# A change to a kernel

A Trainium2 kernel in Tile. Each change is traced through the code before it is run; then its result is given, and at the end why.

## The inputs

From the reference program:

~~~python
D_MODEL = 1024
BATCH = 1
SEQ = 256
DEPTH = 2
GRID_W = 64
CTX_LEN = 256
ATT_HEADS = 8
ATT_KV_HEADS = 2
ATT_HEAD_DIM = 64
ATT_GROUP = ATT_HEADS // ATT_KV_HEADS
WINDOW = 128
ATT_BLOCK = 128
ATT_SPAN = ATT_BLOCK + 2 * WINDOW
ROPE_THETA = 10000.0
ML_HEADS = 4
ML_QK_DIM = 64
ML_V_DIM = 128
ML_CHUNK = 64
ML_CONV = 5
GATE_CAP = 15.0
ATT_WIDTH = ATT_HEADS * ATT_HEAD_DIM
ATT_KV_WIDTH = ATT_KV_HEADS * ATT_HEAD_DIM
ML_QK_WIDTH = ML_HEADS * ML_QK_DIM
ML_WIDTH = ML_HEADS * ML_V_DIM
ML_GATES = 4 * ML_HEADS
MIX_WIDTH = ATT_WIDTH + ML_WIDTH
SPLIT_SIZES = (ATT_WIDTH, ATT_KV_WIDTH, ATT_KV_WIDTH, ML_QK_WIDTH, ML_QK_WIDTH, ML_WIDTH, ML_WIDTH, ML_GATES)
IN_WIDTH = ATT_WIDTH + 2 * ATT_KV_WIDTH + 2 * ML_QK_WIDTH + 2 * ML_WIDTH + ML_GATES
FFN_DIM = 2816
N_EXPERTS = 8
TOP_K = 2
EPS = 1e-6
HEAD_DIM = 64
N_MIX_HEADS = D_MODEL // HEAD_DIM
CONV_WIDTH = D_MODEL // 4
CONV_GROUPS = CONV_WIDTH // HEAD_DIM
RET_HEADS = (N_MIX_HEADS - CONV_GROUPS) // 2
def setup_inputs(seed=0):
    out = dict(first_inputs(seed))
    for name, value in second_inputs(seed + 1).items():
        if name != "x":
            out[name + "_2"] = value
    return out
def setup_inputs(seed=0):
    import zlib
    import numpy as np
    out = dict(_drawn_inputs(seed))
    spreads = {}
    factors = {'norm1_g': 3.488,
     'norm2_g': 3.143,
     'conv_b': 7.092,
     'attn_sink': 8.0,
     'g_att': 5.706,
     'g_ml': 7.583,
     'b_router': 8.0,
     'rel_bias_2': 5.198}
    for name, (base, spread) in spreads.items():
        noise = np.random.default_rng([zlib.crc32(name.encode()), seed]).standard_normal(out[name].shape)
        drawn = base * np.exp(spread * noise) if base else spread * noise
        out[name] = jnp.asarray(drawn.astype(out[name].dtype))
    for name, factor in factors.items():
        out[name] = (out[name] * factor).astype(out[name].dtype)
    return out
~~~

## The kernel

This version passes the check below. Parts that the changes do not touch are left out, as marked.

~~~python
from contextlib import ExitStack, contextmanager
import numpy as np
import concourse.bass as bass
import concourse.tile as tile
from concourse import mybir
from concourse.bass import ds
from concourse._compat import with_exitstack
F32 = mybir.dt.float32
F32R = mybir.dt.float32r
BF = mybir.dt.bfloat16
I32 = mybir.dt.int32
U32 = mybir.dt.uint32
AF = mybir.ActivationFunctionType
ALU = mybir.AluOpType
AX = mybir.AxisListType.X
PSUM = bass.MemoryType.PSUM
D = 1024
KC = 8
S = 256
T = 512
FF = 2816
NFC = FF // 128
NEG = -1.0e30
# ... lines 24 to 29 stand in the diff
            ("ln1_g_2", 16), ("ln1_b_2", 16), ("ln2_g_2", 16), ("ln2_b_2", 16),
            ("conv_w_2", 12), ("ffn_conv_w_2", 132)]
VEC = {}
_o = 0
for _n, _r in VEC_ROWS:
    VEC[_n] = _o
    _o += _r
NV = _o
CBLOB = {}
_o = 0
for _n, _w in [("ident", 128), ("UO", 256), ("OL", 256), ("MF", 256), ("MB", 256), ("rope_p", 128),
# ... lines 41 to 52 left out
def constants():
# ... lines 54 to 68 left out
    P = np.zeros((128, 128), f)
# ... lines 70 to 90 left out
    P = np.zeros((128, 128), f)
# ... lines 92 to 105 left out
    dec = np.zeros((128, 6, S), f)
# ... lines 107 to 115 left out
    buck = np.where(n < 16, n, np.minimum(large, 31))
# ... lines 117 to 145 left out
        for c0 in (768, 2304):
# ... lines 147 to 160 left out
    for k0, n, cols in piece_list(name):
# ... lines 162 to 167 left out
    for k0, n, cols in piece_list(name):
# ... lines 169 to 174 left out
def tile_kernel(ctx, tc, A, out, dbg=None, stop=None, mark=lambda s: None):
    nc = tc.nc
    V, SC, PE, GP = nc.vector, nc.scalar, nc.tensor, nc.gpsimd
# ... lines 178 to 181 left out
    cst = ctx.enter_context(tc.tile_pool(name="cst", bufs=1))
    ring = ctx.enter_context(tc.tile_pool(name="ring", bufs=1))
    ps = ctx.enter_context(tc.tile_pool(name="ps", bufs=1, space=PSUM))
    dram = ctx.enter_context(tc.tile_pool(name="dr", bufs=1, space=bass.MemoryType.DRAM))
    NB = {"A": 2, "S": 3, "T": 2, "P": 1}
    turn = [0]
    def bank(tag="A"):
        return ps.tile([128, 512], F32, name="bk" + tag, tag=tag, bufs=NB[tag])
    def bank2():
        turn[0] += 1
        return bank("ASS"[turn[0] % 3])
    xT = cst.tile([128, KC, T], F32, name="xT")
    vec = cst.tile([128, NV], F32, name="vec")
    cb = cst.tile([128, NCB], F32, name="cb")
    nc.scalar.dma_start(vec, A["vecs"])
    nc.scalar.dma_start(cb[:, :NC1], A["consts"][:, :NC1])
    def C(n, lo=0, hi=None):
        o, w = CBLOB[n]
        return cb[:, o + lo:o + (w if hi is None else hi)]
    def vcol(n, j, k=1):
        return vec[:, VEC[n] + j:VEC[n] + j + k]
# ... lines 203 to 210 stand in the diff
    seq = {"raw": 0, "hl": 0}
    def slot(kind, dt):
        which = 1 if kind == "raw" else 2
        turn = seq[kind] % sum(r[which] for r in rings)
        seq[kind] += 1
        for r in rings:
            if turn < r[which]:
                return r[0].tile([128, 2048 if kind == "raw" else 1024], dt, name=kind, tag=kind, bufs=r[which])
            turn -= r[which]
    def load(name, i, layer=None):
# ... lines 221 to 225 left out
        nc.sync.dma_start(raw[:, :n * w], bass.AP(tensor=src.tensor, offset=src.offset + base,
# ... lines 227 to 231 left out
    def piece(name, i, layer=None):
        raw, n, w = ahead.pop((name, i, layer), None) or load(name, i, layer)
        g = -(-n // -(-n // (1024 // w)))
        H, L = [], []
        for k in range(0, n, g):
            m = min(g, n - k) * w
            hi, lo = slot("hl", F32R), slot("hl", F32R)
            r = raw[:, k * w:k * w + m]
            SC.copy(hi[:, :m], r)
            V.tensor_sub(lo[:, :m], r, hi[:, :m].bitcast(F32))
            for j in range(0, m, w):
                H.append(hi[:, j:j + w])
                L.append(lo[:, j:j + w])
        return H, L
    def mm3(o, wh, wl, xh, xl, start, stop):
        PE.matmul(o, wh, xh, start=start, stop=False)
        PE.matmul(o, wh, xl, start=False, stop=False)
        PE.matmul(o, wl, xh, start=False, stop=stop)
    def mm3t(o, th, tl, wh, wl, start, stop):
        PE.matmul(o, th, wh, start=start, stop=False)
        PE.matmul(o, th, wl, start=False, stop=False)
        PE.matmul(o, tl, wh, start=False, stop=stop)
    def hilo(hi, lo, src, scale=None):
        SC.copy(hi, src)
        V.tensor_sub(lo, src, hi.bitcast(F32))
    cur = {}
    def t2k(name, dt=F32):
        return cur["w"].tile([128, 512], dt, name=name, tag="t2k", bufs=cur["n2"])
    def t1k(name, dt=F32):
        return cur["w"].tile([128, 256], dt, name=name, tag="t1k", bufs=cur["n1"])
    def big(name, shape=(4, T), dt=F32R):
        return cur["b"].tile([128] + list(shape), dt, name=name, tag="big", bufs=cur["nb"])
    @contextmanager
    def phase(name, nb, n2, n1):
        with tc.tile_pool(name=name, bufs=1, reuse_waits="tile") as p:
# ... lines 267 to 278 left out
    V.tensor_add(sel, C("ident", 0, 2)[0:4], C("ident", 2, 4)[0:4])
# ... lines 280 to 315 left out
    def rstd_of(o, p, eps):
        t = rows("sq", o.shape[-1])
        SC.activation(o, p, AF.Abs_reciprocal_sqrt, bias=small[:, eps:eps + 1])
        V.scalar_tensor_tensor(t, p, EPS[eps], o, op0=ALU.add, op1=ALU.mult)
        V.scalar_tensor_tensor(t, t, -0.5, o, op0=ALU.mult, op1=ALU.mult)
        V.scalar_tensor_tensor(o, t, 1.5, o, op0=ALU.add, op1=ALU.mult)
    def rows(name, N):
        return ring.tile([128, 512], F32, name=name, tag=name, bufs=2 if name == "sq" else 1)[:, :N]
# ... lines 324 to 334 left out
    def adaln(N, a=None, b=None, full=None):
        xa, seen, P, acc = [], [], [], []
        def chunk(c):
            if a is not None and not xa:
                xa.extend([full[:, c, :] for c in range(KC)] if full is not None else big8("xa"))
            sq = rows("sq" if seen else "rstd", N)
# ... lines 341 to 357 left out
        def rest():
            r = factor()
            hi, lo = (None, None) if full is not None else act_pair()
            for c in range(KC):
                V.tensor_mul(xa[c][:, :N], xa[c][:, :N], r)
                for s, h in halves(N):
                    if full is not None:
                        SC.activation(xa[c][:, h], xa[c][:, h], AF.Identity, bias=b[:, c, s:s + 1])
                        continue
                    SC.activation(hi[c][:, h], xa[c][:, h], AF.Identity, bias=b[:, c, s:s + 1])
                    V.scalar_tensor_tensor(lo[c][:, h], xa[c][:, h], b[:, c, s:s + 1], hi[c][:, h].bitcast(F32),
                                           op0=ALU.add, op1=ALU.subtract)
            return hi, lo
        return chunk, factor, rest
    def residual(l, c, p, N, j):
        for s in range(N // S):
            V.scalar_tensor_tensor(xT[:, c, s * S:(s + 1) * S], p[:, s * S:(s + 1) * S], mod[l][:, j + c, s:s + 1],
                                   xT[:, c, s * S:(s + 1) * S], op0=ALU.mult, op1=ALU.add)
    def gemm_fm(wh, wl, j, hi, lo, t0, N, p=None, start=True, stop=True, k0=0):
        if p is None:
            p = bank()[:, :N]
        n = len(wh)
        for kc in range(n):
# ... lines 381 to 386 stand in the diff
        if True:
            vtok = mx.tile([128, 4, 128], F32, name="vtok")
            gsm = mx.tile([128, 4, 16], F32, name="gsm")
            bg = mx.tile([128, 16], F32, name="bg")
            GP.dma_start(bg, bass.AP(tensor=A["b_gates"].tensor, offset=A["b_gates"].offset + 16 * l, ap=[[0, 128], [1, 16]]))
            snk = mx.tile([128, 8], F32, name="snk")
            GP.dma_start(snk, bass.AP(tensor=A["attn_sink"].tensor, offset=A["attn_sink"].offset + 8 * l, ap=[[0, 128], [1, 8]]))
            vm = mx.tile([128, 4, 4, 129], F32, name="vm")
            V.memset(vm[:, :, :, 128:129], 1.0)
            cin = [mx.tile([128, 2, 260], F32, name=f"cin{i}") for i in range(2)]
# ... lines 397 to 399 left out
            qk = big("qk", (4, 2, S), F32)
# ... lines 401 to 405 left out
            def tmpm(tag, w=512, bufs=2, dt=F32):
                return mx.tile([128, w], dt, name=tag, tag=tag, bufs=bufs)
            mark(f"mix{l}.w_in")
            def pieces(*ids):
                ws = [piece("w_in", i, l) for i in ids]
                return sum((w[0] for w in ws), []), sum((w[1] for w in ws), [])
            w = pieces(0, 1)
            pv = [bank(t)[:, :328] for t in "SSSP"]
# ... lines 414 to 426 left out
            def gates():
# ... lines 428 to 432 left out
                fl = mx.tile([128, 4, 2, 4], F32, name="fl")
# ... lines 434 to 444 left out
                for st in range(2):
                    c0, c1 = 2 * st, 2 * st + 1
                    p = bank("T")
                    pv = p[:, :16].rearrange("p (t d h) -> p t d h", t=2, d=2)
# ... lines 449 to 570 left out
                    def turned():
                        pt = bank("T")
                        for k in range(nk):
                            PE.transpose(pt[:, k * 128:(k + 1) * 128], hold["P"][:, k * 128:(k + 1) * 128], ident)
                        PT = hold["PT"] = t2k("PT")
                        (SC.copy if g or i % 2 else V.tensor_copy)(PT[:, :NK], pt[:, :NK])
# ... lines 577 to 617 left out
            def rope(dst, src):
                p = bank("T")
                PE.matmul(p[:, :S], C("rope_p"), src, start=True, stop=True)
                t2 = t1k("rp2")
# ... lines 622 to 646 left out
            mark(f"mix{l}.conv")
            w = pieces(4)
            for j in range(2):
                conv_chunk(2 + j, gemm_fm(*w, j, hi, lo, 0, T), (0, 1))
            wh, wl = piece("w_in", 5, l)
            p = gemm_fm(wh, wl, 0, hi, lo, 0, T)
            kf = t2k("kf")
            SC.copy(kf, p)
            rope(kf[:, :S], kf[:, :S])
            for g in range(2):
                b = slice(64 * g, 64 * g + 64)
                o = slice(64 - 64 * g, 128 - 64 * g)
                SC.copy(K1[g][b, :], kf[b, :])
                V.tensor_sub(K2[g][b, :], kf[b, :], K1[g][b, :].bitcast(F32))
                SC.copy(K1[g][o, :], kf[b, :])
                V.tensor_sub(K2[g][o, :], kf[b, :], K1[g][b, :].bitcast(F32))
# ... lines 663 to 689 stand in the diff
            for f in job((6,), [lambda w, j=j: queries(Q[0], j, w) for j in range(2)], 2)[1:]:
                f()
            w = pieces(7)
            for j in range(2):
                conv_chunk(j, gemm_fm(*w, j, hi, lo, 0, NX), (0,) if last else (0, 1))
            gates()
            units = [u for st in sts for u in attend(0, Q[0], st)]
            jv = job((2, 3), [lambda w, t=t: values(t, w) for t in range(4)], 1.4)
            Q[1] = big("qst")
            jq = job((8,), [lambda w, j=j: queries(Q[1], j, w) for j in range(2)], NX // 256)
            mods = [mod_piece(*todo.pop(0)) for _ in range(FE[l])]
            run(units, [jv] + mods[0:3] + [jq] + mods[3:6])
            mods = mods[6:]
            mh, ml = act_pair()
            def finish(st, ml_part):
                tt = slice(2 * st, 2 * st + 2)
# ... lines 706 to 721 left out
                def turn(c):
                    p = bank("T")
                    for t in range(2):
                        src = att if c < 4 else hml
                        PE.transpose(p[:, t * 128:(t + 1) * 128], src[:, 2 * st + t, (c % 4) * 128:(c % 4 + 1) * 128], ident)
                    if c < 4:
                        z, g = p[:, :S], vcol("g_att", 4 * l + c)
                    else:
                        z, g = t1k("zz"), gh[:, 4 * l + c - 4:4 * l + c - 3]
                        V.scalar_tensor_tensor(z, om[:, c - 4, cols], 1.0, p[:, :S], op0=ALU.add, op1=ALU.mult)
                    SC.activation(mh[c][:, cols], z, AF.Copy, scale=g)
                    V.scalar_tensor_tensor(ml[c][:, cols], z, g, mh[c][:, cols].bitcast(F32), op0=ALU.mult, op1=ALU.subtract)
                c0 = 4 if ml_part else 0
# ... lines 735 to 739 left out
            units, early, late = [], [], []
# ... lines 741 to 780 left out
        chunk, factor, _ = adaln(T)
# ... lines 782 to 790 left out
        hi, lo = act_pair()
# ... lines 792 to 801 left out
        def after(c):
            if not nxt:
                nxt.extend(adaln(T, *mod_scale(0, 2, "norm2_g")))
            nxt[0](c)
# ... lines 806 to 811 left out
        hi, lo = nxt[2]()
        for k0, n in ((0, 8), (8, 8), (16, 6)):
# ... lines 814 to 852 left out
        hi, lo = nxt[2]()
        nxt = []
        def after(c):
            if not nxt:
                nxt.extend(adaln(S, *mod_scale(1, 2, "norm2_g"), xT[:, :, S:]))
            nxt[0](c)
# ... lines 859 to 864 left out
    with phase("moe", 0, 3, 0) as mp:
# ... lines 866 to 878 left out
        GP.dma_start(br, bass.AP(tensor=A["b_router"].tensor, offset=A["b_router"].offset, ap=[[0, 128], [1, 8]]))
# ... lines 880 to 893 left out
            w2 = rp.tile([128, 2], F32, name="w2", bufs=2)
# ... lines 895 to 967 left out
        for e in range(8):
# ... lines 969 to 974 left out
            ws = mp.tile([128, 1], F32, name="ws", bufs=2)
# ... lines 976 to 982 left out
            for i in range(11):
                p = bank()
                for k in range(2):
                    wh, wl = piece("exp_w13", 2 * i + k, e)
# ... lines 987 to 993 left out
                pt = bank("T")
# ... lines 995 to 1003 left out
            for i in range(11):
                if i == IGA and j == 1 and e < 7:
                    nx = gather(e + 1)
                wh, wl = piece("exp_w2", i, e)
# ... lines 1008 to 1012 left out
            yh = mp.tile([128, D], F32R, name="yh")
            yl = mp.tile([128, D], F32R, name="yl")
            for q in range(2):
                sl = slice(q * 512, (q + 1) * 512)
                SC.activation(yh[:, sl], yb[q], AF.Copy, scale=ws)
                V.scalar_tensor_tensor(yl[:, sl], yb[q], ws, yh[:, sl].bitcast(F32), op0=ALU.mult, op1=ALU.subtract)
            back = (e, yh, yl, OT)
        scatter(*back)
        mark("moe.end")
        rings.pop()
        mpx.close()
        dump("accY", accY)
    dump("x4", xT)
    if stop == "moe":
        return
    mark("b2.pre")
# ... lines 1029 to 1036 stand in the diff
    def pair8():
        hi = b2.tile([128, KC, S], F32R, name="ph", tag="ph", bufs=2)
        lo = b2.tile([128, KC, S], F32R, name="pl", tag="pl", bufs=2)
        return [hi[:, c, :] for c in range(KC)], [lo[:, c, :] for c in range(KC)]
    X = [xT[:, c, :S] for c in range(KC)]
    hi, lo = pair8()
    r = nxt[1]()
    for c in range(KC):
        SC.activation(X[c], X[c], AF.Copy, scale=vcol("final_g", c))
    for c in range(KC):
        V.tensor_mul(X[c], X[c], r)
        hilo(hi[c], lo[c], X[c])
    dump("xsb", xT)
    def position_bias():
# ... lines 1051 to 1274 stand in the diff
                for q in range(3):
                    wh, wl = piece("w_down_2", 3 * c + q, l)
                    n = len(wh)
                    for j in range(2):
# ... lines 1279 to 1299 stand in the diff
    e1 = ds(ev, 1)
    def tile_of(tag, shape, bufs=1):
        return mp.tile([128] + list(shape), F32, name="o" + tag, tag=tag, bufs=bufs)
    col = tile_of("ocol", (2, 3))
    for t in range(2):
        V.tensor_copy(col[:, t, 0:1], rank[:, t, e1])
        V.tensor_copy(col[:, t, 1:2], sel8[:, t, e1])
        V.tensor_copy(col[:, t, 2:3], cmb[:, t, e1])
        V.tensor_scalar(col[:, t, 0:1], col[:, t, 0:1], -128.0, None, op0=ALU.add)
    O = tile_of("O", (2, 128))
    for t in range(2):
        V.tensor_scalar(O[:, t, :], C("iota"), col[:, t, 0:1], col[:, t, 1:2], op0=ALU.is_equal, op1=ALU.mult)
    ws = tile_of("ws", (1,), 2)
# ... lines 1313 to 1339 left out
    for i in range(11):
        pp = bank()
# ... lines 1342 to 1348 left out
        pt = bank("T")
# ... lines 1350 to 1403 left out
~~~

## The check

Each version is built for the chip and then run in the instruction-level simulator with its race detector on. The run must end, and the outputs must be finite and agree with the reference within bounds. A version can fail by a data race, a semaphore race, a deadlock, NaN or inf, wrong values, a read of memory that it has not written, or a refusal by the build. The simulator fills memory that was never written with NaN and refuses most reads of bytes that still belong to an earlier tile. Tile gives a tile its slot at its first write; tiles of one tag take their slots in the order in which the code first writes them, while other ready work may be reordered; a deadlock over slots is found when the kernel is built.

## Change 1, to the kernel above

~~~diff
--- before.py
+++ after.py
@@ -24,6 +24,7 @@
 ALPHA = (2.0 * 2) ** 0.25
 EPS = (1e-6, 1e-5)
 NPRE, R2, ISC, IGA = 6, (3, 3), 2, 3
+NT1 = 8
 FB, FC, FD, FE = 2, 2, (0, 1, 1, 1, 1, 1, 1, 1, 1, 1, 1), (12, 10)
 VEC_ROWS = [("c", 8), ("c_ctx", 8), ("norm1_g", 16), ("norm2_g", 16), ("final_g", 8), ("b_mod", 96),
             ("conv_w", 40), ("conv_b", 8), ("g_att", 8), ("g_ml", 8),
@@ -203,8 +204,8 @@
     ident = C("ident")
     ones = C("UO", 128)
     small = cst.tile([128, 8], F32, name="small")
-    for i, e in enumerate(EPS):
-        V.memset(small[:, i:i + 1], e)
+    for i, e in enumerate(EPS + (4 * EPS[1],)):
+        V.memset(small[:, (0, 1, 3)[i]:(0, 1, 3)[i] + 1], e)
     V.memset(small[:, 2:3], 1.0)
     eps6, eps5, one1 = small[:, 0:1], small[:, 1:2], small[:, 2:3]
     rings = [(ring, 3, 8)]
@@ -381,6 +382,29 @@
             mm3(p, wh[kc][:, j * 128:(j + 1) * 128], wl[kc][:, j * 128:(j + 1) * 128],
                 hi[k0 + kc][:, t0:t0 + N], lo[k0 + kc][:, t0:t0 + N], start and kc == 0, stop and kc == n - 1)
         return p
+    def runner():
+        flight = []
+        def run(units, jobs):
+            flat = []
+            for i, jb in enumerate(jobs):
+                if i == 0:
+                    flat.append((0, jb[1]))
+                for k, f in enumerate(jb[2:]):
+                    flat.append((jb[0], f))
+                    if k == 0 and i + 1 < len(jobs):
+                        flat.append((0, jobs[i + 1][1]))
+            total = sum(c for c, _ in flat)
+            done = 0
+            for k, u in enumerate(units):
+                flight.append(u)
+                for d in range(min(3, len(flight))):
+                    if flight[-1 - d][d]:
+                        flight[-1 - d][d]()
+                while flat and (flat[0][0] == 0 or done * len(units) < (k + 1) * total):
+                    c, f = flat.pop(0)
+                    done += c
+                    f()
+        return run
     def token_mixing(l, last, hi, lo, after):
         NX = S if last else T
         mx = cur["b"]
@@ -663,27 +687,7 @@
             def job(ids, fs, cost):
                 w = []
                 return [cost, lambda: w.extend(pieces(*ids))] + [lambda f=f: f(w) for f in fs]
-            flight = []
-            def run(units, jobs):
-                flat = []
-                for i, jb in enumerate(jobs):
-                    if i == 0:
-                        flat.append((0, jb[1]))
-                    for k, f in enumerate(jb[2:]):
-                        flat.append((jb[0], f))
-                        if k == 0 and i + 1 < len(jobs):
-                            flat.append((0, jobs[i + 1][1]))
-                total = sum(c for c, _ in flat)
-                done = 0
-                for k, u in enumerate(units):
-                    flight.append(u)
-                    for d in range(min(3, len(flight))):
-                        if flight[-1 - d][d]:
-                            flight[-1 - d][d]()
-                    while flat and (flat[0][0] == 0 or done * len(units) < (k + 1) * total):
-                        c, f = flat.pop(0)
-                        done += c
-                        f()
+            run = runner()
             mark(f"mix{l}.att0")
             sts = (0,) if last else (1, 0)
             Q = [big("qst"), None]
@@ -1029,8 +1033,8 @@
     b2 = ctx.enter_context(tc.tile_pool(name="b2", bufs=1))
     cb2 = b2.tile([128, NCB2], F32, name="cb2")
     GP.dma_start(cb2, A["consts2"])
-    bias = b2.tile([128, 6, S], F32, name="bias")
-    cur.update(b=b2, w=b2, nb=4, n2=4, n1=6)
+    bias = b2.tile([128, 6, 384], F32, name="bias")
+    cur.update(b=b2, w=b2, nb=4, n2=6, n1=NT1)
     def C2(n):
         o, w = CBLOB2[n]
         return cb2[:, o:o + w]
@@ -1051,224 +1055,340 @@
         rbt = b2.tile([33, 6], F32, name="rbt")
         V.memset(rbt, NEG)
         GP.dma_start(rbt[0:32, :], A["rel_bias_2"])
-        p = bank("T")
-        PE.matmul(p[0:6, :384], rbt, C2("buck")[0:33, :], start=True, stop=True)
-        u = b2.tile([6, 384], F32, name="u")
-        V.tensor_copy(u, p[0:6, :384])
-        ud = dram.tile([6, 384], F32, name="ud")
-        nc.sync.dma_start(ud, u)
-        for h in range(6):
-            hk = t2k("hk")
-            nc.sync.dma_start(hk[:, :256], bass.AP(tensor=ud.tensor, offset=ud.offset + 384 * h, ap=[[1, 128], [1, 256]]))
+        hk = b2.tile([128, 6, 256], F32, name="hk")
+        def rows_of():
             p = bank("T")
-            PE.matmul(p[:, :256], C2("anti"), hk[:, :256], start=True, stop=True)
-            V.tensor_copy(bias[:, h, :], p[:, :256])
-    def layernorm(l, which):
+            PE.matmul(p[0:6, :384], rbt, C2("buck")[0:33, :], start=True, stop=True)
+            u = b2.tile([6, 384], F32, name="u")
+            V.tensor_copy(u, p[0:6, :384])
+            ud = dram.tile([6, 384], F32, name="ud")
+            nc.sync.dma_start(ud, u)
+            nc.sync.dma_start(hk, bass.AP(tensor=ud.tensor, offset=ud.offset, ap=[[1, 128], [384, 6], [1, 256]]))
+        def spread(h):
+            p = bank("T")
+            PE.matmul(p[:, :256], C2("anti"), hk[:, h, :], start=True, stop=True)
+            V.tensor_copy(bias[:, h, 128:384], p[:, :256])
+            SC.copy(bias[:, h, 0:128], p[:, 128:256])
+        return rows_of, spread
+    def layernorm(l, which, final=False):
         g, b = f"ln{which}_g_2", f"ln{which}_b_2"
-        hi, lo = pair8()
-        p = bank("T")
-        for c in range(KC):
-            PE.matmul(p[:, :S], ones, X[c], start=c == 0, stop=c == KC - 1)
-        mu = t1k("mu")
-        SC.activation(mu, p[:, :S], AF.Copy, scale=1.0 / D)
-        p = bank("T")
-        for c in range(KC):
-            V.tensor_sub(X[c], X[c], mu)
-            sq = t1k("sq")
+        sh, s1, s2 = [b2.tile([128, S], F32, name=n) for n in ("lnsh", "lns1", "lns2")]
+        pp = []
+        def squares(c):
+            sq = t1k("sq") if c else s2
             SC.activation(sq, X[c], AF.Square, scale=1.0 / 32.0)
-            PE.matmul(p[:, :S], ones, sq, start=c == 0, stop=c == KC - 1)
-        r = t1k("rstd")
-        rstd_of(r, p[:, :S], 1)
-        for c in range(KC):
-            V.tensor_mul(X[c], X[c], r)
-            V.tensor_scalar(X[c], X[c], vcol(g, 8 * l + c), vcol(b, 8 * l + c), op0=ALU.mult, op1=ALU.add)
-            hilo(hi[c], lo[c], X[c])
-        return hi, lo
-    def chunks(i, l, hi, lo):
-        wh, wl = piece("w_in_2", i, l)
-        p = bank2()
-        out = []
-        for j in range(wh[0].shape[1] // 128):
-            out.append(gemm_fm(wh, wl, j, hi, lo, 0, S, p[:, j * S:(j + 1) * S]))
-        return out
-    def mixer(l, hi, lo):
-        with tc.tile_pool(name=f"hm{l}", bufs=1) as mx:
-            def tok3(i):
-                t3 = mx.tile([128, 2, 384], F32, name=f"tok{i}")
-                P2 = [bank2()[:, :384] for _ in range(2)]
-                k0 = 0
-                for q in range(2):
-                    wh, wl = piece("w_in_2", i + q, l)
-                    n = len(wh)
-                    for t in range(2):
-                        for kc in range(n):
-                            mm3t(P2[t], hi[k0 + kc][:, t * 128:(t + 1) * 128], lo[k0 + kc][:, t * 128:(t + 1) * 128],
-                                 wh[kc], wl[kc], q == 0 and kc == 0, q == 1 and kc == n - 1)
-                    k0 += n
-                for t in range(2):
+            return sq
+        def add_up(c):
+            sq = squares(c)
+            if c == 1:
+                V.tensor_add(s1, X[0], X[1])
+            if c > 1:
+                V.tensor_add(s1, s1, X[c])
+            if c:
+                V.tensor_add(s2, s2, sq)
+        def chunk(c, p):
+            if c == 2:
+                ps_ = bank("T")
+                PE.matmul(ps_[:, :S], ones, s1, start=True, stop=True)
+                SC.activation(sh, ps_[:, :S], AF.Copy, scale=1.0 / 256.0)
+                for k in range(KC):
+                    if k < 2:
+                        V.tensor_sub(X[k], X[k], sh)
+                    else:
+                        V.scalar_tensor_tensor(X[k], X[k], ALPHA, sh, op0=ALU.mult, op1=ALU.subtract)
+                    if k == 3:
+                        V.tensor_add(X[c], X[c], p)
+                for k in range(3):
+                    add_up(k)
+                return
+            if c < 2:
+                V.scalar_tensor_tensor(X[c], X[c], ALPHA, p, op0=ALU.mult, op1=ALU.add)
+                if c == 1:
+                    V.tensor_add(s1, X[0], X[1])
+                return
+            V.tensor_add(X[c], X[c], p)
+            if c < KC - 2:
+                return add_up(c)
+            if c == KC - 2:
+                pp.append(bank("T"))
+                PE.matmul(pp[0][:, :S], ones, s1, start=True, stop=False)
+                PE.matmul(pp[0][:, S:2 * S], ones, s2, start=True, stop=False)
+            sq = squares(c)
+            PE.matmul(pp[0][:, :S], ones, X[c], start=False, stop=c == KC - 1)
+            PE.matmul(pp[0][:, S:2 * S], ones, sq, start=False, stop=c == KC - 1)
+        def rest():
+            hi, lo = (None, None) if final else pair8()
+            mu, r = t1k("mu"), t1k("rstd")
+            m2, v = t1k("m2"), t1k("var")
+            SC.activation(m2, pp[0][:, :S], AF.Square, scale=1.0 / D)
+            SC.activation(mu, pp[0][:, :S], AF.Copy, scale=1.0 / D)
+            V.tensor_sub(v, pp[0][:, S:2 * S], m2)
+            V.tensor_sub(X[0], X[0], mu)
+            rstd_of(r, v, 1)
+            for c in range(KC):
+                if c:
+                    V.tensor_sub(X[c], X[c], mu)
+                V.tensor_mul(X[c], X[c], r)
+                gc, bc = vcol(g, 8 * l + c), vcol(b, 8 * l + c)
+                if not final:
+                    SC.activation(hi[c], X[c], AF.Identity, scale=gc, bias=bc)
+                if final and c % 2:
+                    V.tensor_scalar(X[c], X[c], gc, bc, op0=ALU.mult, op1=ALU.add)
+                    nc.sync.dma_start(out[:, c - 1:c + 1, :], xT[:, c - 1:c + 1, :S])
+                else:
+                    SC.activation(X[c], X[c], AF.Identity, scale=gc, bias=bc)
+                if not final:
+                    V.tensor_sub(lo[c], X[c], hi[c].bitcast(F32))
+            return hi, lo
+        return chunk, rest
+    def mixer(l, hi, lo, after):
+        with tc.tile_pool(name=f"hm{l}", bufs=1, reuse_waits="tile") as mx:
+            def pieces(*ids):
+                ws = [piece("w_in_2", i, l) for i in ids]
+                return sum((w[0] for w in ws), []), sum((w[1] for w in ws), [])
+            def tok(P2, t3, w, k, t):
+                for kc in k:
+                    mm3t(P2[t], hi[kc][:, t * 128:(t + 1) * 128], lo[kc][:, t * 128:(t + 1) * 128],
+                         w[0][kc], w[1][kc], kc == 0, kc == KC - 1)
+                if kc == KC - 1:
                     SC.copy(t3[:, t, :], P2[t])
-                return t3
-            rv = tok3(0)
+            def tile3(name, shape=(3, S)):
+                return mx.tile([128] + list(shape), F32, name=name)
+            rv, mv = tile3("rv", (2, 384)), tile3("mv", (2, 384))
+            qr, kr, qm, km, rg = [tile3(n) for n in ("qr", "kr", "qm", "km", "rg")]
+            yt, ym = tile3("yt", (2, 384)), tile3("ym", (2, 384))
+            cc, cx, cy = tile3("cc", (2, S)), tile3("cx", (2, S + 2)), tile3("cy", (2, S))
+            V.memset(cx[:, :, 0:2], 0.0)
             mh, ml = pair8()
-            qr = mx.tile([128, 3, S], F32, name="qr")
-            kr = mx.tile([128, 3, S], F32, name="kr")
-            for i in range(3):
-                for j, p in enumerate(chunks(4 + i, l, hi, lo)):
-                    dst, j = ((qr, 0), (qr, 1), (qr, 2), (kr, 0), (kr, 1), (kr, 2))[2 * i + j]
+            pend = []
+            def flush():
+                while pend:
+                    pend.pop(0)()
+            def gemm(f):
+                P = []
+                def step(w, j):
+                    if j == 0:
+                        P.append(bank())
+                    p = gemm_fm(*w, j, hi, lo, 0, S, P[0][:, j * S:(j + 1) * S])
+                    flush()
+                    f(j, p)
+                return step
+            def job(i, f, n=2):
+                w = []
+                st = gemm(f)
+                return [1, lambda: w.extend(pieces(i))] + [lambda j=j: st(w, j) for j in range(n)]
+            def rotated(dst):
+                def f(j, p):
+                    t, k = dst[j]
                     s = t1k("rs")
                     SC.copy(s, p)
-                    pr = bank("T")
-                    PE.matmul(pr[:, :S], C2("rot_p"), s, start=True, stop=True)
-                    t2 = t1k("r2")
-                    V.tensor_mul(t2, pr[:, :S], C2("rot_s"))
-                    V.tensor_mul(s, s, C2("rot_c"))
-                    V.tensor_add(dst[:, j, :], s, t2)
-            mark(f"b2.{l}.ret")
+                    def turn():
+                        pr = bank("T")
+                        PE.matmul(pr[:, :S], C2("rot_p"), s, start=True, stop=True)
+                        t2 = t1k("r2")
+                        V.tensor_mul(t2, pr[:, :S], C2("rot_s"))
+                        V.tensor_mul(s, s, C2("rot_c"))
+                        V.tensor_add(t[:, k, :], s, t2)
+                    pend.append(turn)
+                return f
+            def plain(dst):
+                def f(j, p):
+                    t, k = dst[j]
+                    SC.activation(t[:, k, :], p, AF.Copy, scale=0.125 if t is qm else 1.0)
+                return f
+            def silu2(k0):
+                def f(j, p):
+                    SC.activation(rg[:, k0 + j, :], p, AF.Tanh, scale=0.5)
+                    V.scalar_tensor_tensor(rg[:, k0 + j, :], rg[:, k0 + j, :], 1.0, p, op0=ALU.add, op1=ALU.mult)
+                return f
+            def conv_c(j, p):
+                SC.copy(cc[:, j, :], p)
+            def conv_h(j, p):
+                V.tensor_mul(cx[:, j, 2:], cc[:, j, :], p)
+                w = lambda k: vcol("conv_w_2", 6 * l + 2 * k + j)
+                SC.activation(cy[:, j, :], cx[:, j, 0:S], AF.Copy, scale=w(0))
+                for k in (1, 2):
+                    V.scalar_tensor_tensor(cy[:, j, :], cx[:, j, k:k + S], w(k), cy[:, j, :], op0=ALU.mult, op1=ALU.add)
+            def conv_b(j, p):
+                V.tensor_mul(cy[:, j, :], cy[:, j, :], p)
+                hilo(mh[6 + j], ml[6 + j], cy[:, j, :])
             dec = C2("decay").rearrange("p (h t) -> p h t", h=6)
-            yt = mx.tile([128, 2, 384], F32, name="yt")
-            W = []
-            po = [bank("S"), bank("S")]
-            for h in range(6):
+            po = [None]
+            def pair_bank(h):
+                if h % 2 == 0:
+                    po[0] = bank("P")
+                return po[0], po[0][:, :256].rearrange("p (t h e) -> p t h e", t=2, h=2)[:, :, h % 2, :]
+            def pv(o, W, v, h):
+                e = slice(64 * h, 64 * h + 64)
+                PE.matmul(o[:, 0, :], W[:, 0:128], v[:, 0, e], start=True, stop=True)
+                PE.matmul(o[:, 1, :], W[:, 128:256], v[:, 0, e], start=True, stop=False)
+                PE.matmul(o[:, 1, :], W[:, 256:384], v[:, 1, e], start=False, stop=True)
+            def retention(h):
                 c, b = h // 2, slice(64 * (h % 2), 64 * (h % 2) + 64)
-                sp = bank("T")
-                PE.matmul(sp[:, :256], kr[b, c, 0:128], qr[b, c, :], start=True, stop=True)
-                PE.matmul(sp[:, 256:384], kr[b, c, 128:256], qr[b, c, 128:256], start=True, stop=True)
-                W = t2k("W")
-                V.tensor_mul(W[:, :256], sp[:, :256], dec[:, h, :])
-                V.tensor_mul(W[:, 256:384], sp[:, 256:384], dec[:, h, 0:128])
-                o = slice(64 * h, 64 * h + 64)
-                PE.matmul(po[0][:, o], W[:, 0:128], rv[:, 0, o], start=True, stop=True)
-                PE.matmul(po[1][:, o], W[:, 128:256], rv[:, 0, o], start=True, stop=False)
-                PE.matmul(po[1][:, o], W[:, 256:384], rv[:, 1, o], start=False, stop=True)
-            for t in range(2):
-                y = t2k("ry")[:, :384].rearrange("p (h e) -> p h e", h=6)
-                pv = po[t][:, :384].rearrange("p (h e) -> p h e", h=6)
-                st = mx.tile([128, 2, 6], F32, name="st", bufs=2)
-                V.tensor_reduce(st[:, 0, :], pv, axis=AX, op=ALU.add)
-                V.tensor_scalar(st[:, 0, :], st[:, 0, :], 1.0 / 64.0, None, op0=ALU.mult)
-                V.tensor_sub(y, pv, st[:, 0, :][:, :, None].to_broadcast([128, 6, 64]))
-                sq = t2k("rsq")[:, :384]
-                SC.activation(sq, y.rearrange("p h e -> p (h e)"), AF.Square, scale=0.125)
-                V.tensor_reduce(st[:, 1, :], sq.rearrange("p (h e) -> p h e", h=6), axis=AX, op=ALU.add)
-                SC.activation(st[:, 1, :], st[:, 1, :], AF.Sqrt, bias=eps5)
-                V.reciprocal(st[:, 1, :], st[:, 1, :])
-                V.tensor_mul(yt[:, t, :].rearrange("p (h e) -> p h e", h=6), y,
-                             st[:, 1, :][:, :, None].to_broadcast([128, 6, 64]))
-            if l == 0:
-                position_bias()
-            mark(f"b2.{l}.w_in2")
-            mv = tok3(2)
-            qm = mx.tile([128, 3, S], F32, name="qm")
-            km = mx.tile([128, 3, S], F32, name="km")
-            for i in range(3):
-                for j, p in enumerate(chunks(7 + i, l, hi, lo)):
-                    dst, j, sc = ((qm, 0, 0.125), (qm, 1, 0.125), (qm, 2, 0.125), (km, 0, 1.0), (km, 1, 1.0),
-                                  (km, 2, 1.0))[2 * i + j]
-                    SC.activation(dst[:, j, :], p, AF.Copy, scale=sc)
-            mark(f"b2.{l}.moba")
-            ym = mx.tile([128, 2, 384], F32, name="ym")
-            po = [bank("S"), bank("S")]
-            den = mx.tile([128, 2, 6], F32, name="dn")
-            for h in range(6):
+                W = []
+                def scores():
+                    sp = bank("S")
+                    PE.matmul(sp[:, :256], kr[b, c, 0:128], qr[b, c, :], start=True, stop=True)
+                    PE.matmul(sp[:, 256:384], kr[b, c, 128:256], qr[b, c, 128:256], start=True, stop=True)
+                    W.append(t2k("W"))
+                    V.tensor_mul(W[0][:, :256], sp[:, :256], dec[:, h, :])
+                    V.tensor_mul(W[0][:, 256:384], sp[:, 256:384], dec[:, h, 0:128])
+                def sums():
+                    p, o = pair_bank(h)
+                    pv(o, W[0], rv, h)
+                    if h % 2 == 0:
+                        return
+                    y = t1k("ry").rearrange("p (g e) -> p g e", g=4)
+                    pg = p[:, :256].rearrange("p (g e) -> p g e", g=4)
+                    st = mx.tile([128, 2, 4], F32, name="st", bufs=2)
+                    V.tensor_reduce(st[:, 0, :], pg, axis=AX, op=ALU.add)
+                    V.tensor_scalar(st[:, 0, :], st[:, 0, :], 1.0 / 64.0, None, op0=ALU.mult)
+                    V.tensor_sub(y, pg, st[:, 0, :][:, :, None].to_broadcast([128, 4, 64]))
+                    sq = t1k("rsq")
+                    SC.activation(sq, y.rearrange("p g e -> p (g e)"), AF.Square, scale=0.125)
+                    V.tensor_reduce(st[:, 1, :], sq.rearrange("p (g e) -> p g e", g=4), axis=AX, op=ALU.add)
+                    SC.activation(st[:, 1, :], st[:, 1, :], AF.Sqrt, bias=small[:, 3:4], scale=4.0)
+                    V.reciprocal(st[:, 1, :], st[:, 1, :])
+                    V.tensor_mul(yt[:, :, 128 * c:128 * c + 128].rearrange("p t (h e) -> p t h e", h=2),
+                                 y.rearrange("p (t h) e -> p t h e", t=2),
+                                 st[:, 1, :].rearrange("p (t h) -> p t h", t=2)[:, :, :, None].to_broadcast([128, 2, 2, 64]))
+                return scores, None, sums
+            def moba(h):
                 c, b = h // 2, slice(64 * (h % 2), 64 * (h % 2) + 64)
-                sp = bank("T")
-                PE.matmul(sp[:, 128:256], qm[b, c, 0:128], km[b, c, 0:128], start=True, stop=True)
-                PE.matmul(sp[:, 256:512], qm[b, c, 128:256], km[b, c, :], start=True, stop=True)
-                z = t2k("z")
-                V.tensor_add(z[:, 128:256], sp[:, 128:256], bias[:, h, 128:256])
-                V.tensor_add(z[:, 256:512], sp[:, 256:512], bias[:, h, :])
-                m = mx.tile([128, 2], F32, name="mm", bufs=4)
-                o = slice(64 * h, 64 * h + 64)
-                for t, (c0, c1) in enumerate(((128, 256), (256, 512))):
-                    V.tensor_reduce(m[:, t:t + 1], z[:, c0:c1], axis=AX, op=ALU.max)
-                V.tensor_scalar(m, m, -1.0, None, op0=ALU.mult)
-                P = t2k("P")
-                for t, (c0, c1) in enumerate(((128, 256), (256, 512))):
-                    SC.activation(P[:, c0:c1], z[:, c0:c1], AF.Exp, bias=m[:, t:t + 1], accum_out=den[:, t, h:h + 1])
-                pt = bank("T")
-                for k in range(1, 4):
-                    PE.transpose(pt[:, k * 128:(k + 1) * 128], P[:, k * 128:(k + 1) * 128], ident)
-                PT = t2k("PT")
-                SC.copy(PT[:, 128:512], pt[:, 128:512])
-                PE.matmul(po[0][:, o], PT[:, 128:256], mv[:, 0, o], start=True, stop=True)
-                PE.matmul(po[1][:, o], PT[:, 256:384], mv[:, 0, o], start=True, stop=False)
-                PE.matmul(po[1][:, o], PT[:, 384:512], mv[:, 1, o], start=False, stop=True)
-            V.reciprocal(den, den)
-            for t in range(2):
-                V.tensor_mul(ym[:, t, :].rearrange("p (h e) -> p h e", h=6),
-                             po[t][:, :384].rearrange("p (h e) -> p h e", h=6),
-                             den[:, t, :][:, :, None].to_broadcast([128, 6, 64]))
-            mark(f"b2.{l}.w_in3")
-            rg = mx.tile([128, 3, S], F32, name="rg")
-            for i in range(2):
-                for j, p in enumerate(chunks(10 + i, l, hi, lo)):
-                    SC.activation(rg[:, 2 * i + j, :], p, AF.Silu)
-            for c in range(3):
+                hold = {}
+                def scores():
+                    sp = bank("S")
+                    PE.matmul(sp[:, 0:128], qm[b, c, 0:128], km[b, c, 0:128], start=True, stop=True)
+                    PE.matmul(sp[:, 128:384], qm[b, c, 128:256], km[b, c, :], start=True, stop=True)
+                    z = t2k("z")
+                    V.tensor_add(z[:, :384], sp[:, :384], bias[:, h, :])
+                    m = mx.tile([128, 2], F32, name="mm", bufs=4)
+                    for t, (c0, c1) in enumerate(((0, 128), (128, 384))):
+                        V.tensor_reduce(m[:, t:t + 1], z[:, c0:c1], axis=AX, op=ALU.max)
+                    V.tensor_scalar(m, m, -1.0, None, op0=ALU.mult)
+                    P = hold["P"] = t2k("P")
+                    if h % 2 == 0:
+                        den[0] = mx.tile([128, 2, 2], F32, name="dn", bufs=3)
+                    hold["den"] = den[0]
+                    for t, (c0, c1) in enumerate(((0, 128), (128, 384))):
+                        SC.activation(P[:, c0:c1], z[:, c0:c1], AF.Exp, bias=m[:, t:t + 1],
+                                      accum_out=den[0][:, t, h % 2:h % 2 + 1])
+                def turned():
+                    pt = bank("T")
+                    for k in range(3):
+                        PE.transpose(pt[:, k * 128:(k + 1) * 128], hold["P"][:, k * 128:(k + 1) * 128], ident)
+                    PT = hold["PT"] = t2k("PT")
+                    SC.copy(PT[:, :384], pt[:, :384])
+                def sums():
+                    p, o = pair_bank(h)
+                    pv(o, hold["PT"], mv, h)
+                    if h % 2 == 0:
+                        return
+                    dn = hold["den"]
+                    V.reciprocal(dn, dn)
+                    V.tensor_mul(ym[:, :, 128 * c:128 * c + 128].rearrange("p t (h e) -> p t h e", h=2),
+                                 p[:, :256].rearrange("p (t h e) -> p t h e", t=2, h=2),
+                                 dn[:, :, :, None].to_broadcast([128, 2, 2, 64]))
+                return scores, turned, sums
+            den = [None]
+            def turn(y, c):
                 p = bank("T")
                 for t in range(2):
-                    PE.transpose(p[:, t * 128:(t + 1) * 128], yt[:, t, c * 128:(c + 1) * 128], ident)
-                V.tensor_mul(rg[:, c, :], rg[:, c, :], p[:, :S])
-                hilo(mh[c], ml[c], rg[:, c, :])
-            for c in range(3):
-                p = bank("T")
+                    PE.transpose(p[:, t * 128:(t + 1) * 128], y[:, t, c * 128:(c + 1) * 128], ident)
+                if y is yt:
+                    V.tensor_mul(rg[:, c, :], rg[:, c, :], p[:, :S])
+                    hilo(mh[c], ml[c], rg[:, c, :])
+                else:
+                    hilo(mh[3 + c], ml[3 + c], p[:, :S])
+            run = runner()
+            w = pieces(0, 1)
+            P2 = [bank2()[:, :384] for _ in range(2)]
+            for kc in range(KC):
                 for t in range(2):
-                    PE.transpose(p[:, t * 128:(t + 1) * 128], ym[:, t, c * 128:(c + 1) * 128], ident)
-                hilo(mh[3 + c], ml[3 + c], p[:, :S])
-            cc = mx.tile([128, 2, S], F32, name="cc")
-            cx = mx.tile([128, 2, S + 2], F32, name="cx")
-            V.memset(cx[:, :, 0:2], 0.0)
-            cbh = mx.tile([128, 2, S], F32, name="cbh")
-            pc = chunks(12, l, hi, lo)
-            for j in range(2):
-                SC.copy(cc[:, j, :], pc[j])
-            pc = chunks(13, l, hi, lo)
-            for j in range(2):
-                V.tensor_mul(cx[:, j, 2:], cc[:, j, :], pc[j])
-            pc = chunks(14, l, hi, lo)
-            for j in range(2):
-                y = t1k("cy")
-                w = lambda k: vcol("conv_w_2", 6 * l + 2 * k + j)
-                V.tensor_scalar(y, cx[:, j, 0:S], w(0), None, op0=ALU.mult)
-                for k in (1, 2):
-                    V.scalar_tensor_tensor(y, cx[:, j, k:k + S], w(k), y, op0=ALU.mult, op1=ALU.add)
-                V.tensor_mul(y, y, pc[j])
-                hilo(mh[6 + j], ml[6 + j], y)
-        mark(f"b2.{l}.w_out")
-        for i in range(4):
-            wh, wl = piece("w_out_2", i, l)
-            for j in range(2):
-                c = 2 * i + j
-                p = gemm_fm(wh, wl, j, mh, ml, 0, S, bank2()[:, :S])
-                V.scalar_tensor_tensor(X[c], X[c], ALPHA, p, op0=ALU.mult, op1=ALU.add)
-    def conv_ffn(l, hi, lo):
-        with tc.tile_pool(name=f"cf{l}", bufs=1) as fp:
+                    tok(P2, rv, w, (kc,), t)
+            if l == 0:
+                pb[0]()
+            qk = [rotated(((qr, 0), (qr, 1))), rotated(((qr, 2), (kr, 0))), rotated(((kr, 1), (kr, 2)))]
+            for i in range(2):
+                for f in job(4 + i, qk[i])[1:]:
+                    f()
+            w2 = []
+            PV = []
+            def tok_step(k, t):
+                if not PV:
+                    PV.extend(bank()[:, :384] for _ in range(2))
+                tok(PV, mv, w2, k, t)
+                flush()
+            jt = [1.5, lambda: w2.extend(pieces(2, 3))] + [lambda t=t: tok_step(range(KC), t) for t in range(2)]
+            jm = [job(7 + i, plain((((qm, 0), (qm, 1)), ((qm, 2), (km, 0)), ((km, 1), (km, 2)))[i])) for i in range(3)]
+            mark(f"b2.{l}.ret")
+            units = [retention(h) for h in range(6)]
+            if l == 0:
+                units += [(None, None, lambda h=h: (pb[1](h), pb[1](h + 1))) for h in (0, 2, 4)]
+            run(units, [job(6, qk[2]), jt] + jm)
+            mark(f"b2.{l}.moba")
+            T = lambda y, c: (None, None, lambda: turn(y, c))
+            M = [moba(h) for h in range(6)]
+            none = (None,) * 3
+            units = M[:3] + [T(yt, 0)] + M[3:4] + [T(yt, 1)] + M[4:5] + [T(ym, 0), T(yt, 2)] + M[5:] + [T(ym, 1), none]
+            run(units, [job(10, silu2(0)), job(11, silu2(2), 1), job(12, conv_c), job(13, conv_h), job(14, conv_b)])
+            mark(f"b2.{l}.w_out")
+            for i in (0, 2):
+                w = [piece("w_out_2", i + j, l) for j in range(2)]
+                P4 = [bank2()[:, :S] for _ in range(4)]
+                for k0, k1 in ((0, 3), (6, 8), (3, 6)):
+                    for c in range(4):
+                        wh, wl = w[c // 2]
+                        gemm_fm(wh[k0:k1], wl[k0:k1], c % 2, mh, ml, 0, S, P4[c], k0 == 0, k0 == 3, k0)
+                    if i == 0 and k0 == 0:
+                        turn(ym, 2)
+                for c in range(4):
+                    after(2 * i + c, P4[c])
+    def conv_ffn(l, hi, lo, after):
+        with tc.tile_pool(name=f"cf{l}", bufs=1, reuse_waits="tile") as fp:
             ca = [fp.tile([128, 2, S + 2], F32, name=f"ca{i}") for i in range(2)]
             for t in ca:
                 V.memset(t[:, :, 0:2], 0.0)
             F = []
+            fh8, fl8 = pair8()
             for i in range(11):
-                wh, wl = piece("w_up_2", 2 * i, l)
-                p = bank()
-                for j in range(2):
-                    gemm_fm(wh, wl, j, hi, lo, 0, S, p[:, j * S:(j + 1) * S])
+                w = [piece("w_up_2", 2 * i, l)]
+                P = [bank()]
+                if i == 0:
+                    w.append(piece("w_up_2", 1, l))
+                    P.append(bank())
+                    for kc in range(KC):
+                        for m in range(4):
+                            wh, wl = w[m // 2]
+                            gemm_fm(wh[kc:kc + 1], wl[kc:kc + 1], m % 2, hi, lo, 0, S,
+                                    P[m // 2][:, m % 2 * S:(m % 2 + 1) * S], kc == 0, kc == KC - 1, kc)
+                else:
+                    for j in range(2):
+                        gemm_fm(*w[0], j, hi, lo, 0, S, P[0][:, j * S:(j + 1) * S])
                 a = ca[i % 2]
-                SC.copy(a[:, :, 2:], p.rearrange("p (j t) -> p j t", j=2))
+                SC.copy(a[:, :, 2:], P[0].rearrange("p (j t) -> p j t", j=2))
                 y = t2k("fy")
                 for j in range(2):
-                    w = lambda k: vcol("ffn_conv_w_2", 66 * l + 22 * k + 2 * i + j)
+                    w_ = lambda k: vcol("ffn_conv_w_2", 66 * l + 22 * k + 2 * i + j)
                     yj = y[:, j * S:(j + 1) * S]
-                    V.tensor_scalar(yj, a[:, j, 0:S], w(0), None, op0=ALU.mult)
+                    V.tensor_scalar(yj, a[:, j, 0:S], w_(0), None, op0=ALU.mult)
                     for k in (1, 2):
-                        V.scalar_tensor_tensor(yj, a[:, j, k:k + S], w(k), yj, op0=ALU.mult, op1=ALU.add)
+                        V.scalar_tensor_tensor(yj, a[:, j, k:k + S], w_(k), yj, op0=ALU.mult, op1=ALU.add)
                 SC.activation(y, y, AF.Gelu)
-                wh, wl = piece("w_up_2", 2 * i + 1, l)
-                p = bank()
-                for j in range(2):
-                    gemm_fm(wh, wl, j, hi, lo, 0, S, p[:, j * S:(j + 1) * S])
-                V.tensor_mul(y, y, p)
-                fh = fp.tile([128, 2, S], F32R, name="fh", bufs=11)
-                fl = fp.tile([128, 2, S], F32R, name="fl", bufs=11)
-                hilo(fh.rearrange("p j t -> p (j t)"), fl.rearrange("p j t -> p (j t)"), y)
+                if i:
+                    w.append(piece("w_up_2", 2 * i + 1, l))
+                    P.append(bank())
+                    for j in range(2):
+                        gemm_fm(*w[1], j, hi, lo, 0, S, P[1][:, j * S:(j + 1) * S])
+                V.tensor_mul(y, y, P[1])
+                if i < 4:
+                    fh, fl = fh8[2 * i:2 * i + 2], fl8[2 * i:2 * i + 2]
+                    for j in range(2):
+                        hilo(fh[j], fl[j], y[:, j * S:(j + 1) * S])
+                else:
+                    fh, fl = [fp.tile([128, 2, S], F32R, name=n, bufs=7) for n in ("fh", "fl")]
+                    hilo(fh.rearrange("p j t -> p (j t)"), fl.rearrange("p j t -> p (j t)"), y)
+                    fh, fl = [[t[:, j, :] for j in range(2)] for t in (fh, fl)]
                 F.append((fh, fl))
             for c in range(4):
                 P2 = [bank2()[:, :S] for _ in range(2)]
@@ -1279,21 +1399,23 @@
                         for kc in range(n):
                             k = 8 * q + kc
                             mm3(P2[j], wh[kc][:, j * 128:(j + 1) * 128], wl[kc][:, j * 128:(j + 1) * 128],
-                                F[k // 2][0][:, k % 2, :], F[k // 2][1][:, k % 2, :], k == 0, k == NFC - 1)
+                                F[k // 2][0][k % 2], F[k // 2][1][k % 2], k == 0, k == NFC - 1)
                 for j in range(2):
-                    V.scalar_tensor_tensor(X[2 * c + j], X[2 * c + j], ALPHA, P2[j], op0=ALU.mult, op1=ALU.add)
+                    after(2 * c + j, P2[j])
+    pb = position_bias()
     for l in range(2):
         mark(f"b2.{l}.w_in")
-        mixer(l, hi, lo)
+        n1 = layernorm(l, 1)
+        mixer(l, hi, lo, n1[0])
         mark(f"b2.{l}.ln1")
-        hi, lo = layernorm(l, 1)
+        hi, lo = n1[1]()
         dump(f"ln1{l}", xT)
         mark(f"b2.{l}.ffn")
-        conv_ffn(l, hi, lo)
+        n2 = layernorm(l, 2, l == 1)
+        conv_ffn(l, hi, lo, n2[0])
         mark(f"b2.{l}.ln2")
-        hi, lo = layernorm(l, 2)
+        hi, lo = n2[1]()
         dump(f"ln2{l}", xT)
-    nc.sync.dma_start(out, xT[:, :, :S])
 def overflow(tc, mp, bank, A, ev, rank, sel8, cmb, htk, accY, C, ident):
     nc = tc.nc
     V, SC, PE = nc.vector, nc.scalar, nc.tensor
~~~

### Trace

1. The hunks in order.
   - `NT1 = 8` is a new constant.
   - `small` gains column 3, holding 4e-5.
   - `runner()` becomes a function and replaces the inline `run` of `token_mixing`.
   - `bias` widens from 256 to 384 columns per head; `n2` goes from 4 to 6 and `n1` from 6 to 8.
   - `position_bias` now returns `rows_of, spread` and uses tile `hk` [128, 6, 256].
   - `layernorm` returns `chunk, rest`, with tiles `lnsh`, `lns1`, `lns2` and one "T" bank `pp` holding two sums.
   - `mixer` becomes units and jobs over bank tags A, S, T, P, and fills `mh`/`ml` from `turn` and `conv_b`.
   - `conv_ffn` interleaves four outputs at `i == 0` and puts F entries 0 to 3 in a `pair8`.
   - The driver loop uses `n1`, `n2`; `out` is stored in `rest`, two chunks at a time.

2. `small`: `(0, 1, 3)[i]` for i = 0, 1, 2 writes columns 0, 1, 3, and column 2 is written with 1.0 by the unchanged line. The new bias reads `small[:, 3:4]`. Sqrt(4·var + 4·eps) is twice the plain root, so `yt` is halved. `silu2` gives p·(1 + tanh(p/2)), which is 2·silu(p). The product is unchanged.

3. `runner()` has the same body as the removed code, so `token_mixing` is unaffected. Its rule matters later: at step k, with u appended, it calls `flight[-1 - d][d]` for d = 0, 1, 2. The third entry of a unit therefore runs two units after it was appended. Nothing is flushed when `run` returns, and only a later call on the same `flight` reaches what is left. Jobs do all finish: at the last k the test is `done < total`.

4. `position_bias`: is `bias` complete before it is read? `spread(h)` writes columns 128:384 and 0:128, which cover all 384. In layer 0 the first run has 9 units, six retention and three spreads at indices 6, 7, 8. The spread of heads 0 and 1 runs at k = 8. Heads 2 and 3 run at k = 0 of the second run, heads 4 and 5 at k = 1. The scores of `M[0]` at k = 0 need head 0, `M[2]` at k = 2 needs head 2, and `M[4]` comes later. Everything is in time, because `flight` survives between the two runs. Dropping the first 128 columns of the score layout also matches: z columns 0:128 take the diagonal block, as bias 0:128 does.

5. Retention: `scores` runs at k = h and `sums` at k = h + 2. The "P" bank is taken at even h and evacuated at odd h, so one buffer serves. In layer 1, with six units in the first run, the sums of heads 4 and 5 run at k = 0 and 1 of the second run. The sums of `M[0]` come at k = 2, so the pairs do not interleave.

6. The second run, unit by unit. The list is `M[:3] + [T(yt, 0)] + M[3:4] + [T(yt, 1)] + M[4:5] + [T(ym, 0), T(yt, 2)] + M[5:] + [T(ym, 1), none]`. Indices: 0 M0, 1 M1, 2 M2, 3 T(yt,0), 4 M3, 5 T(yt,1), 6 M4, 7 T(ym,0), 8 T(yt,2), 9 M5, 10 T(ym,1), 11 none. That makes 12 units.
   `T = lambda y, c: (None, None, lambda: turn(y, c))` puts the work in the third entry, so it runs at index + 2:
   - T(yt,0) at k = 5, T(yt,1) at 7, T(ym,0) at 9 and T(yt,2) at 10.
   - M5's `sums` at k = 11, where `flight[-3]` is index 9.
   - T(ym,1), index 10, would need k = 12.
   The loop ends at k = 11. At that step index 10 is `flight[-2]`, and only its second entry, None, is looked at.

7. Is `turn(ym, 1)` reached elsewhere? `run` is not called again in this `mixer`, and `run = runner()` makes a fresh `flight` for the next layer. The only direct call is `turn(ym, 2)` in the w_out loop. So `turn(ym, 1)` runs in neither layer.

8. Who else writes `mh[4]` and `ml[4]`? `turn` on `yt` writes `mh[c]` for c = 0..2; on `ym` it writes `mh[3 + c]`, here reached for c = 0 and 2, so 3 and 5. `conv_b` writes `mh[6 + j]`, so 6 and 7. Chunk 4 has no writer.
   It is read: the w_out loop takes `(3, 6)` with `gemm_fm(wh[k0:k1], wl[k0:k1], c % 2, mh, ml, ..., k0)`, so `hi[k0 + kc]` is chunks 3, 4, 5 for each of the first four outputs. The matmul moves 256 columns of `mh[4]` and `ml[4]`.

9. What do those bytes hold? `ph` and `pl` have `bufs=2`. The initial `hi, lo = pair8()` takes one slot of each; `mh`, `ml` of layer 0 take the second ones, whose first use this is. No write of this tile has reached chunk 4. The bytes are either never written or left from an earlier tile of that space. Both are reads the check refuses. The read does not depend on scheduling.

10. `layernorm` sums. At c = 2 the shift is the mean of the first 256 channels; X[0] and X[1] lose it, the others become ALPHA·X − sh, and p is added to X[2]. `add_up(0..2)` rebuilds `s1` and `s2` from shifted values.
    At c = 6, `PE.matmul(pp[0][:, :S], ones, s1, start=True, stop=False)` is followed by the same with `s2` into `pp[0][:, S:2 * S]`, start=True, in one bank. The Trainium skill (PSUM page) states that a first matmul clears the written bits of the whole 2 KiB bank over the quadrants it touches. The second start clears the bits of the first sum, so the next `start=False` into `:S` overwrites. `mu` would then hold chunks 6 and 7 only: finite but wrong.

11. `conv_ffn` at `i == 0`: kc is outer, m inner, and m = 0, 1 share `P[0]`. The start of m = 1 at kc = 0 clears the bits of m = 0, so kc = 1 overwrites the kc = 0 part of m = 0. The same happens in `P[1]` for m = 2. By the same page these are wrong values too, later than step 8 in program order.

12. Slots of the new tags. The third `pair8` (ln1's `rest`) waits for the initial pair, last read by the mixer's projections; the fourth (`fh8`) waits for `mh`, last read in w_out. Both readers precede those writes in the code. The four `P4` banks cycle "ASS", so four in a row take at most two A and three S. `pp` holds one of two T banks until `rest`. No slot cycle shows. The total space of b2 with the mixer pool cannot be formed, since the sizes of `cb2` and `cst` are left out.

13. Final store: `nc.sync.dma_start(out[:, c - 1:c + 1, :], ...)` at c = 1, 3, 5, 7 covers all eight chunks after both are written. It closes.

14. Weighing. The lost `turn(ym, 1)` is certain on every schedule and is met first, in layer 0's w_out, before chunk 6 of the norm. On the chip, by the PSUM page, the shared-bank sums and the interleaved up-projection would give wrong values afterwards. The forecast is a refused read of unwritten chunk 4 of `mh`/`ml`; NaN in the outputs would be the same fault seen later.

Verdict before the run: it reads memory that it has not written, or goes out of bounds (chance of passing: 3 in 100).

### Result

The version read memory that it had not written, or went out of bounds.

~~~text
RuntimeError: Attempt to read data for sbuf tensor kr_16051 (id: 2856) accessed memory that's potentially conflicting with
  - raw_15905 (line 219, id: 2827)
~~~

## Trying a fix

The message says that a read of `kr_16051` met bytes that still belong to `raw_15905`, so that part of `kr` had no write before the read. `rotated` defers its work: `pend.append(turn)`, and the next `step` or `tok_step` calls `flush()`. Jobs 4 and 5 make four steps, the last for `(kr, 0)`, so its `turn` is still pending when they end. `run` calls a unit before any job, so `retention(0)` reads `kr[b, c, 0:128]` with c = 0 first. The change's deferral set this off. A `flush()` after the two jobs supplies the write; later chunks are flushed in time. The same slip of work left pending is step 6's `turn(ym, 1)`, which needs one more `none`. The shared-bank starts of steps 10 and 11 are mended too.

~~~diff
--- before.py
+++ after.py
@@ -1111,10 +1111,10 @@
                 return add_up(c)
             if c == KC - 2:
-                pp.append(bank("T"))
+                pp.extend(bank("T") for _ in range(2))
                 PE.matmul(pp[0][:, :S], ones, s1, start=True, stop=False)
-                PE.matmul(pp[0][:, S:2 * S], ones, s2, start=True, stop=False)
+                PE.matmul(pp[1][:, :S], ones, s2, start=True, stop=False)
             sq = squares(c)
             PE.matmul(pp[0][:, :S], ones, X[c], start=False, stop=c == KC - 1)
-            PE.matmul(pp[0][:, S:2 * S], ones, sq, start=False, stop=c == KC - 1)
+            PE.matmul(pp[1][:, :S], ones, sq, start=False, stop=c == KC - 1)
         def rest():
             hi, lo = (None, None) if final else pair8()
@@ -1123,5 +1123,5 @@
             SC.activation(m2, pp[0][:, :S], AF.Square, scale=1.0 / D)
             SC.activation(mu, pp[0][:, :S], AF.Copy, scale=1.0 / D)
-            V.tensor_sub(v, pp[0][:, S:2 * S], m2)
+            V.tensor_sub(v, pp[1][:, :S], m2)
             V.tensor_sub(X[0], X[0], mu)
             rstd_of(r, v, 1)
@@ -1313,4 +1313,5 @@
                 for f in job(4 + i, qk[i])[1:]:
                     f()
+            flush()
             w2 = []
             PV = []
@@ -1331,5 +1332,5 @@
             M = [moba(h) for h in range(6)]
             none = (None,) * 3
-            units = M[:3] + [T(yt, 0)] + M[3:4] + [T(yt, 1)] + M[4:5] + [T(ym, 0), T(yt, 2)] + M[5:] + [T(ym, 1), none]
+            units = M[:3] + [T(yt, 0)] + M[3:4] + [T(yt, 1)] + M[4:5] + [T(ym, 0), T(yt, 2)] + M[5:] + [T(ym, 1), none, none]
             run(units, [job(10, silu2(0)), job(11, silu2(2), 1), job(12, conv_c), job(13, conv_h), job(14, conv_b)])
             mark(f"b2.{l}.w_out")
@@ -1358,6 +1359,6 @@
                     w.append(piece("w_up_2", 1, l))
                     P.append(bank())
-                    for kc in range(KC):
-                        for m in range(4):
+                    for s, kc in [(s, kc) for s in range(2) for kc in range(KC)]:
+                        for m in (s, s + 2):
                             wh, wl = w[m // 2]
                             gemm_fm(wh[kc:kc + 1], wl[kc:kc + 1], m % 2, hi, lo, 0, S,
~~~

`flush()` writes `kr` chunk 0 before `retention(0)`; chunks 1 and 2 are flushed at k = 0 and 1. With 13 units `turn(ym, 1)` runs at k = 12, and `rg` is still ready at k = 5. The two norm sums take both T banks, which nothing else asks for before `rest`. In `conv_ffn` each bank closes one half's sum before the other starts. The risk is a slot cycle over weights or a further hidden fault; neither shows in the printed code. Chance of passing: 80 in 100.

The patched version passed the check.

The run confirms the patch as a whole: `flush()` and the second `none` put each write before its reader. That cures the fault; the patched version was not run on a chip. A `flush()` at the head of retention's `scores` would serve too. The bank hunks were not tested alone, so the run does not prove them needed; the written-bits rule in step 10 is what calls for them. They give up a free T bank and the interleaving of all four outputs at `i == 0`.

## Why change 1 failed

The rule is the stated check: the simulator refuses most reads of memory that the version has not written, which includes bytes that still belong to an earlier tile, and it refused this matmul's read of `kr`. What protected these lines in the old kernel was that `V.tensor_add(dst[:, j, :], s, t2)` ran at once, inside the loop, before retention. On a chip the write is issued after the read in program order, so the scores would use foreign bytes: harm.

The same rule covers chunk 4 of `mh` and `ml`, which step 8 shows without a writer.

The trace in hindsight. The outcome was reached by a wrong cause. Step 14 decided it. Its "is met first" is false: `retention(0)` reads unwritten `kr` at k = 0 of the first run, before the second run and w_out. Step 5 gives `scores` at k = h rightly but never asks who wrote `kr`; `pend` was not traced.

The lost `turn(ym, 1)` of steps 6 to 9 recounts correctly: index 10 would need k = 12, and the loop ends at 11. It is a later fault that the failing run did not reach. The patched version lengthens the list to 13 units, so that turn runs. The shared-bank faults of steps 10 and 11 were also not reached, and the patched version changes those lines together with the rest, so the two results settle neither.

To carry over. When a change defers writes to a pending list and hands readers to a step scheduler, list what is still pending when the scheduler starts and check that no unit reads any of it before a flush.
